# A change to a kernel

A Trainium2 kernel in raw Bass. Each change is traced through the code before it is run; then its result is given, and at the end why.

## The inputs

From the reference program:

~~~python
D_MODEL = 1024
BATCH = 1
SEQ = 1024
DEPTH = 1
MEM_LEN = 256
MLA_HEADS = 8
MLA_NOPE = 64
MLA_ROPE = 32
MLA_V = 64
MLA_Q_RANK = 256
MLA_KV_RANK = 128
FOX_HEADS = 8
FOX_HEAD_DIM = 64
MIX_WIDTH = MLA_HEADS * MLA_V + FOX_HEADS * FOX_HEAD_DIM
IN_COLS = MLA_Q_RANK + MLA_KV_RANK + MLA_ROPE + 3 * FOX_HEADS * FOX_HEAD_DIM + FOX_HEADS
X_HEADS = 4
X_HEAD_DIM = D_MODEL // X_HEADS
N_EXPERTS = 32
TOP_K = 4
D_EXPERT = D_MODEL
SWIGLU_LIMIT = 7.0
SWIGLU_ALPHA = 1.702
ROPE_THETA = 10000.0
Q_BLOCK = 128
EPS = 1e-6
kernel_name = "hymba_mla_fox_memxattn_moe"
_drawn_inputs = setup_inputs
def setup_inputs(seed: int = 0) -> dict:
    key = jax.random.key(seed)
    ks = jax.random.split(key, 32)
    f32 = jnp.float32
    L = DEPTH
    nrm = lambda k, shape, fan_in: jax.random.normal(k, shape, f32) * (fan_in ** -0.5)
    gain = lambda k, shape: 1.0 + 0.02 * jax.random.normal(k, shape, f32)
    small = lambda k, shape: 0.01 * jax.random.normal(k, shape, f32)
    return {
        "x": jax.random.normal(ks[0], (BATCH, SEQ, D_MODEL), f32),
        "mem": jax.random.normal(ks[1], (BATCH, MEM_LEN, D_MODEL), f32),
        "ln_mix": gain(ks[2], (L, D_MODEL)),
        "w_in": nrm(ks[3], (L, D_MODEL, IN_COLS), D_MODEL),
        "q_norm": gain(ks[4], (L, MLA_Q_RANK)),
        "w_q_up": nrm(ks[5], (L, MLA_Q_RANK, MLA_HEADS * (MLA_NOPE + MLA_ROPE)), MLA_Q_RANK),
        "kv_norm": gain(ks[6], (L, MLA_KV_RANK)),
        "w_kv_up": nrm(ks[7], (L, MLA_KV_RANK, MLA_HEADS * (MLA_NOPE + MLA_V)), MLA_KV_RANK),
        "b_forget": jax.random.uniform(ks[8], (L, FOX_HEADS), f32, minval=1.0, maxval=4.0),
        "g_out_mla": gain(ks[9], (L, MLA_HEADS * MLA_V)),
        "g_out_fox": gain(ks[10], (L, FOX_HEADS * FOX_HEAD_DIM)),
        "w_o": nrm(ks[11], (L, MIX_WIDTH, D_MODEL), MIX_WIDTH),
        "ln_cross": gain(ks[12], (L, D_MODEL)),
        "mem_norm": gain(ks[13], (L, D_MODEL)),
        "w_xq": nrm(ks[14], (L, D_MODEL, D_MODEL), D_MODEL),
        "w_mem_kv": nrm(ks[15], (L, D_MODEL, 2 * D_MODEL), D_MODEL),
        "w_xo": nrm(ks[16], (L, D_MODEL, D_MODEL), D_MODEL),
        "ln_ffn": gain(ks[17], (L, D_MODEL)),
        "w_router": nrm(ks[18], (L, D_MODEL, N_EXPERTS), D_MODEL),
        "b_router": small(ks[19], (L, N_EXPERTS)),
        "w_gate_up": nrm(ks[20], (L, N_EXPERTS, D_MODEL, 2 * D_EXPERT), D_MODEL),
        "b_gate_up": small(ks[21], (L, N_EXPERTS, 2 * D_EXPERT)),
        "w_down": nrm(ks[22], (L, N_EXPERTS, D_EXPERT, D_MODEL), D_EXPERT),
        "b_down": small(ks[23], (L, N_EXPERTS, D_MODEL)),
        "ln_final": gain(ks[24], (D_MODEL,)),
    }
def setup_inputs(seed=0):
    import zlib
    import numpy as np
    out = dict(_drawn_inputs(seed))
    spreads = {}
    factors = {'ln_cross': 5.987,
     'mem_norm': 4.406,
     'b_gate_up': 39.974,
     'b_down': 45.84,
     'ln_final': 8.115,
     'ln_ffn': 5.517,
     'b_router': 6.986}
    for name, (base, spread) in spreads.items():
        noise = np.random.default_rng([zlib.crc32(name.encode()), seed]).standard_normal(out[name].shape)
        drawn = base * np.exp(spread * noise) if base else spread * noise
        out[name] = __import__('jax').numpy.asarray(drawn.astype(out[name].dtype))
    for name, factor in factors.items():
        out[name] = (out[name] * factor).astype(out[name].dtype)
    return out
~~~

## The kernel

This version passes the check below. Parts that the changes do not touch are left out, as marked.

~~~python
from contextlib import ExitStack
import concourse.bass as bass
import numpy as np
from concourse import mybir
F32 = mybir.dt.float32
BF16 = mybir.dt.bfloat16
I32 = mybir.dt.int32
U32 = mybir.dt.uint32
ALU = mybir.AluOpType
ACT = mybir.ActivationFunctionType
AX = mybir.AxisListType.X
P = 128
# ... lines 13 to 16 left out
        self.full = sem(name + "_full")
        self.free = sem(name + "_free")
        self.base = 0
    def after(self, fills):
        later = object.__new__(Handoff)
        later.full, later.free, later.base = self.full, self.free, self.base + fills
# ... lines 23 to 26 left out
    S.T, S.D = x.shape[1:]
    S.NT, S.KD = S.T // P, S.D // P
    S.M = mem.shape[1]
    S.MT = S.M // P
    S.QR, S.KR, S.RO = 256, 128, 32
    S.H, S.DN, S.DV = 8, 64, 64
    S.DQ = S.DN + S.RO
    S.FW = S.H * S.DV
    S.LAT = S.QR + S.KR + S.RO + S.H
    S.IN = S.LAT + 3 * S.FW
    S.XH, S.XD = 4, S.D // 4
    S.E = w_router.shape[-1]
    S.TOP = 4
    S.CAP = 256
    S.MORE = S.T * S.TOP // (S.CAP + 1)
    S.ITEMS = S.E + S.MORE
    S.CLASSES = 6
    return S
def build(nc, S, a, out):
    T, D, NT, KD, H, FW, E, CAP = S.T, S.D, S.NT, S.KD, S.H, S.FW, S.E, S.CAP
    ctx = ExitStack()
    with ctx:
        def sem(name):
            return ctx.enter_context(nc.semaphore(name))
        base = (nc.sbuf_base + 63) // 64 * 64
# ... lines 52 to 72 left out
        g_lat, g_out = gains[:, 4 * KD:4 * KD + 3], gains[:, 4 * KD + 3:]
# ... lines 74 to 84 left out
        CN, XN, RN = 0, 16, 24
# ... lines 86 to 98 left out
        more = keep("more", [P, 4, E])
# ... lines 100 to 106 left out
        vm_t = Region(55, 63)("vm_t", [P, KD, S.M])
        w_mem_k = Region(15, 47)("w_mem_k", [P, KD, D])
        w_mem_v = Region(95, 127)("w_mem_v", [P, KD, D])
        r = Region(63, 95)
# ... lines 111 to 117 stand in the diff
        v_fox = r("v_fox", [P, NT, FW])
        r = Region(134, 207)
        w_in = r("w_in", [P, KD, S.IN])
        w_qu = r("w_qu", [P, 2, H * S.DQ])
        w_ku = r("w_ku", [P, H * 2 * S.DN])
        r = Region(15, 47)
        x_sb = Region(130, 134)("x_sb", [P, D])
        xt = r("xt", [P, KD, P])
# ... lines 126 to 149 stand in the diff
        w_o = Region(95, 127)("w_o", [P, KD, D])
        o_t = Region(127, 159)("o_t", [P, KD, T])
        r = Region(175, 191)
        prob = [r(f"prob{a_}", [P, T]) for a_ in range(2)]
# ... lines 154 to 253 left out
        d_q = scratch("d_q", [H, S.DQ, T])
        d_k = scratch("d_k", [H, S.DQ, T])
        d_fq = scratch("d_fq", [FW, T])
        d_fk = scratch("d_fk", [FW, T])
        d_cneg = scratch("d_cneg", [H, T])
# ... lines 259 to 263 left out
        bank = [ctx.enter_context(nc.psum_tensor(f"bank{b}", [P, 512], F32)) for b in range(4)]
        wide = [ctx.enter_context(nc.psum_tensor(f"wide{b}", [P, 1024], F32)) for b in range(2)]
        pt = bank[0:2]
        pp = bank[2:4]
        def bank_u(g):
            return wide[0][:, g * 512:(g + 1) * 512]
# ... lines 270 to 282 stand in the diff
        B_PAIRS = [(y, i) for y in range(2) for i in B_TILES]
        B_ROWS = (NT, NP - 1)
        B_MIX = [(NT + 2 * (n // S.MT), n // S.MT, n % S.MT) for n in range(S.XH * S.MT)]
        assert S.XH * S.MT * P == S.XH * S.M and B_MIX[-1][0] < NP - 1
# ... lines 287 to 318 left out
        ld = {n: sem("ld_" + n) for n in (
            "small", "mem", "mem_1", "w_mem_v", "w_in", "rope", "w_o", "w_xq", "w_xo",
            "w_r", "bias", "g_fin", "swapped", "last_heads")}
# ... lines 322 to 333 left out
        m_pt = [Handoff(sem, f"pt{b}") for b in range(2)]
        m_pp = [Handoff(sem, f"pp{b}") for b in range(2)]
        a_pt = [m_pt[b].after(S.MT * KD // 8) for b in range(2)]
        a_pp = [m_pp[b].after((KD // 2 + S.MT * D // 512) // 2) for b in range(2)]
# ... lines 338 to 351 left out
        a_x = Handoff(sem, "a_x")
        a_ss, a_rstd, a_lss, a_lrstd = sem("a_ss"), sem("a_rstd"), sem("a_lss"), sem("a_lrstd")
        a_xt, a_latn, a_latt = sem("a_xt"), sem("a_latn"), sem("a_latt")
        a_pu = [Handoff(sem, f"a_pu{b}") for b in range(2)]
# ... lines 356 to 363 stand in the diff
        b_s = [Handoff(sem, f"b_s{b}") for b in range(2)]
        b_low = sem("b_low")
        b_p = [sem(f"b_p{a_}") for a_ in range(2)]
        b_ptd, b_pta = sem("b_ptd"), sem("b_pta")
# ... lines 368 to 450 left out
        def apart(eng):
            eng.sem_inc(passed, 1)
# ... lines 453 to 456 left out
        def _(sp):
            def load(dst, src, s):
                sp.dma_start(dst, src).then_inc(s, 16)
# ... lines 460 to 463 left out
            for g in range(KD // 2):
                load(w_mem_k[:, :, g * 2 * P:(g + 1) * 2 * P],
                     rows(a["w_mem_kv"][0])[:, :, g * 2 * P:(g + 1) * 2 * P], mem_k_in[g])
            load(w_mem_v[:, :, :], rows(a["w_mem_kv"][0])[:, :, D:2 * D], ld["w_mem_v"])
            load(bf_row[:, :], a["b_forget"][0].partition_broadcast(P), ld["swapped"])
            load(br_row[:, :], a["b_router"][0].partition_broadcast(P), ld["swapped"])
            for c in range(2):
                for g in range(2):
                    load(swapped[g * S.DN:(g + 1) * S.DN, c, :],
                         a["const"][(1 - g) * S.DN:(2 - g) * S.DN, 2 * c * P:(2 * c + 1) * P], ld["swapped"])
            w = rows(a["w_in"][0])
            cut = S.LAT - H
            load(w_in[:, :, 0:cut], w[:, :, 0:cut], ld["w_in"])
# ... lines 477 to 483 stand in the diff
            load(sin[:, :, :], a["sin"].rearrange("(t p) c -> p t c", p=P), ld["rope"])
            def load_x(i):
# ... lines 486 to 519 stand in the diff
                for dst, src in ((q_mla, d_q), (k_mla, d_k)):
                    load(dst[:, :, :], src[bass.ds(h * 2, 2), :, :].rearrange("h d t -> d h t"), b_in[0].full)
            def mix_load(h, last=False):
                if last:
                    sp.wait_ge(b_v, 2 * HP - 1)
                load(mix_w[last][:, :, :], rows(a["w_xo"][0])[:, :, bass.ds(h * MIX, MIX)], mix_in)
# ... lines 526 to 633 left out
        def _(po):
            po.memset(ones[:, :], 1.0).then_inc(init, 1)
            po.memset(half[:, :], -0.5).then_inc(init, 1)
            def power(dst, src, n, k):
                po.tensor_scalar(dst, src, 1.0 / n, EPS, ALU.mult, ALU.add)
                po.drain()
                return po.tensor_tensor(dst, dst, half[:, 0:k], ALU.pow)
            for t in range(S.MT):
                po.wait_ge(m_ss, t + 1)
                power(mem_ss[:, 2 + t:3 + t], mem_ss[:, t:t + 1], D, 1).then_inc(m_rs, 1)
# ... lines 644 to 647 left out
            po.tensor_copy(mv[:, :, 0], pcol.to_broadcast([P, NT]))
            po.tensor_copy(ident_b[:, :], ident).then_inc(init, 1)
            po.tensor_scalar(mask_b[:, :], mask, -1.0, None, ALU.mult).then_inc(init, 1)
            po.wait_ge(ld["swapped"], 96)
# ... lines 652 to 657 stand in the diff
                apart(po)
                power(st_a[:, 6:7], st_a[:, 2:3], S.QR, 1)
                power(st_a[:, 7:8], st_a[:, 3:4], S.KR, 1).then_inc(a_lrstd, 1)
            def a_pre(i):
                po.wait_ge(a_ss, i + 1)
# ... lines 663 to 673 stand in the diff
            a_latent(NT - 1)
            barrier(po, 2)
            po.sem_inc(b_all.free, 1)
            def values_of(h, y):
                po.tensor_copy(v_now[y][:, :, :], (v_mla, v_fox)[y][:, :, bass.ds(h * P, P)]).then_inc(b_v, 1)
            def normalise(h, y):
                po.wait_ge(b_all.full, 32 * (2 * h + y + 1))
                apart(po)
# ... lines 682 to 710 left out
            def rows_of(src, hd, i, use):
                po.wait_ge(hd.free, use)
                apart(po)
                po.tensor_copy(row[:, :], src[:, bass.ds(i, 1), :].rearrange("p o c -> p (o c)")).then_inc(hd.full, 1)
            po.sem_inc(x_row.free, 1)
            po.wait_ge(c_ss, c_ss_done)
            power(rstd[:, CN:CN + 2 * NT], sums[:, CN:CN + 2 * NT], FW, 2 * NT).then_inc(c_rstd, 1)
# ... lines 718 to 783 left out
            def scatter(i):
                po.wait_ge(e_y.full, i + 1)
                apart(po)
                for hb in range(2):
                    po.indirect_dma_start(
                        out=d_sum, out_offset=bass.IndirectOffsetOnAxis(ap=sidx[:, hb:hb + 1], axis=0),
                        in_=y_sb[:, hb, :], in_offset=None,
                        bounds_check=T - 1, oob_is_err=False, compute_op=ALU.add).then_inc(e_y.free, 16)
                po.wait_ge(e_y.free, 32 * (i + 1))
                po.sem_inc(e_left, 1)
            po.sem_inc(e_left, 1)
# ... lines 795 to 823 left out
            def put_last_rows():
# ... lines 825 to 829 left out
                po.sem_inc(e_left, 1)
# ... lines 831 to 837 left out
        def _(ac):
            for t in range(S.MT):
                ac.wait_ge(mem_in[t], 16)
                ac.activation(mem_n[:, t, :], mem_sb[:, t, :], ACT.Square, accum_out=mem_ss[:, t:t + 1])
                ac.drain().then_inc(m_ss, 1)
# ... lines 843 to 851 stand in the diff
                ac.wait_ge(a_x.full, 16 * (i + 1))
# ... lines 853 to 865 stand in the diff
                ac.wait_ge(a_fz, i + 1)
                ac.activation(sq_a[:, 0:S.QR], lat[:, 0:S.QR], ACT.Square, accum_out=st_a[:, 2:3])
                ac.activation(sq_a[:, S.QR:S.QR + S.KR], lat[:, S.QR:S.QR + S.KR], ACT.Square,
                              accum_out=st_a[:, 3:4])
                ac.drain().then_inc(a_lss, 1)
                ac.activation(fz[:, 2, :], fz[:, 1, :], ACT.Exp)
# ... lines 872 to 887 stand in the diff
                for g in range(2):
                    ac.wait_ge(a_pu[g].full, 2 * i + 1)
# ... lines 890 to 911 stand in the diff
            arrive(ac)
            def b_exp(h, p, a_, first=False):
                y, i = B_PAIRS[p]
                L = P * (i + 1)
# ... lines 916 to 921 left out
                e = ac.activation(prob[a_][:, 0:L], (wide, biased)[y][a_][:, 0:L], ACT.Exp, bias=low[:, n:n + 1], scale=-1.0,
                                  accum_out=rs[:, n:n + 1])
# ... lines 924 to 926 left out
            def b_second(h, p, a_):
                y, i = B_PAIRS[p]
                if i >= 4:
                    b, k = B_PLAN[p][a_][1]
                    ac.wait_ge(b_pt[b].full, b_pt[b].base + B_PT[b] * h + k)
                    ac.activation(prob_t[0][a_][:, 4:i + 1, :].rearrange("p k t -> p (k t)"), pt[b][:, 0:(i - 3) * P],
                                  ACT.Copy).then_inc(b_pt[b].free, 1)
                    ac.drain().then_inc(b_pta, 1)
            def b_out(h, p):
# ... lines 936 to 938 left out
                ac.activation(o_t[:, bass.ds(h + y * HP, 1), i * P:(i + 1) * P].rearrange("p o t -> p (o t)"), pp[b][:, 0:P],
                              ACT.Copy).then_inc(b_po[b].free, 1)
# ... lines 941 to 963 left out
            for s in range(2):
                ac.sem_inc(mix_free[s], 16)
# ... lines 966 to 968 left out
            for hd in c_w:
                ac.sem_inc(hd.free, 1)
# ... lines 971 to 976 left out
            for hd in (x_s, *x_w):
                ac.sem_inc(hd.free, 1)
            def x_square(i):
                ac.wait_ge(x_h, i + 1)
                apart(ac)
                ac.activation(sq_c[:, :], h_res[:, bass.ds(i, 1), :].rearrange("p o c -> p (o c)"), ACT.Square,
                              accum_out=sum_now[:, :])
                ac.drain().then_inc(r_ss, 1)
            def r_rows(i):
                ac.wait_ge(r_rstd, i + 1)
                apart(ac)
                ac.activation(rn[:, bass.ds(i, 1), :].rearrange("p o c -> p (o c)"),
                              h_res[:, bass.ds(i, 1), :].rearrange("p o c -> p (o c)"), ACT.Copy,
                              scale=rstd[:, bass.ds(RN + i, 1)])
                ac.drain().then_inc(r_rn, 1)
            def x_queries(i):
                for g in range(2):
                    ac.wait_ge(x_pp[g].full, x_pp_use(g, i))
                    ac.activation(qx_t[:, 4 * g:4 * g + 4, :].rearrange("p k t -> p (k t)"), pp[g][:, :],
                                  ACT.Copy).then_inc(x_pp[g].free, 1)
                ac.drain().then_inc(x_qx, 1)
            def x_body(i, before, more=True):
                ac.wait_ge(x_nm, i + 1)
                apart(ac)
                for hh in range(S.XH):
                    e = ac.activation(px[:, hh, :], wide[0][:, hh * S.M:(hh + 1) * S.M], ACT.Exp,
                                      bias=st_x[:, 8 + hh:9 + hh], scale=xscale[:, bass.ds(i, 1)],
                                      accum_out=st_x[:, 12 + hh:13 + hh])
# ... lines 1005 to 1023 left out
            for hd in e_dn:
                ac.sem_inc(hd.free, 1)
            ac.sem_inc(e_yt, 1)
# ... lines 1027 to 1038 left out
            def rows_back(i, more_shares=0):
                ac.wait_ge(e_left, i + 1)
                ac.wait_ge(e_share, 32 * (i + 1) + more_shares)
                for g in range(4):
# ... lines 1043 to 1045 left out
                    ac.activation(y_sb[:, hb, half_d * 512:(half_d + 1) * 512], wide[1][:, b * 512:(b + 1) * 512],
                                  ACT.Copy, scale=share[:, hb:hb + 1]).then_inc(e_rows[b].free, 1)
                ac.drain().then_inc(e_y.full, 1)
            def nothing_back():
                for b in range(2):
                    ac.wait_ge(e_rows[b].full, rows_use(b, -1, 2))
                    ac.sem_inc(e_rows[b].free, 1)
# ... lines 1053 to 1057 left out
            def step(i, e, before, first=False, last=False):
                for m in range(KD):
                    ac.wait_ge(e_glu, KD * i + m + 1)
                    ac.activation(sig[m % 2][:, :], glu[m % 2][:, :], ACT.Sigmoid, scale=1.702).then_inc(e_sig, 1)
# ... lines 1062 to 1067 left out
                for m in range(KD):
# ... lines 1069 to 1071 left out
                    if last:
                        if m % 2 == 1:
                            ac.sem_inc(e_dn[b].free, 1)
                        if m % 4 == 3:
                            ac.sem_inc(e_w[4 + m // 4].free, 1)
# ... lines 1077 to 1081 left out
                    if m % 4 == 3:
                        ac.sem_inc(e_w[4 + m // 4].free, 1)
# ... lines 1084 to 1091 left out
            for b in range(2):
                ac.wait_ge(e_rows[b].free, rows_use(b, E - 1, 1) + 1)
                ac.activation(y_sb[:, 1, b * 512:(b + 1) * 512], last_rows[:, b * 512:(b + 1) * 512], ACT.Square,
                              accum_out=sum_l[:, b:b + 1])
# ... lines 1096 to 1099 left out
            further_blocks(ac, ac_further, lambda: ac.sem_inc(e_y.full, 1), lambda: squares(range(NT), 3))
        @block.tensor
        def _(pe):
# ... lines 1103 to 1106 left out
            def product(dst, parts, n=None):
                n = n or len(parts)
                for k, (l, r_) in enumerate(parts):
                    m = pe.matmul(dst, l, r_, start=(k == 0), stop=(k == n - 1))
                return m
# ... lines 1112 to 1136 left out
            for g in range(KD // 2):
                b = n % 2
                pe.wait_ge(m_pp[b].free, n // 2 + 1)
                for j in range(2):
                    c = 2 * g + j
                    m = product(pp[b][:, j * S.M:(j + 1) * S.M],
                                [(w_mem_v[:, k, c * P:(c + 1) * P], mem_t[:, k, :]) for k in range(KD)])
                m.then_inc(m_pp[b].full, 1)
                n += 1
            def turn(use, b, srcs):
# ... lines 1147 to 1153 stand in the diff
                pe.wait_ge(a_pp[b].free, a_pp[b].base + 2 * i + k)
                for kk in range(KD):
                    m = pe.matmul(pp[b][:, 0:c1 - c0], xt[:, kk, :], w_in[:, kk, c0:c1], start=kk == 0, stop=kk == KD - 1)
# ... lines 1157 to 1179 stand in the diff
                    pe.wait_ge(a_pu[g].free, 2 * i + 1)
# ... lines 1181 to 1203 stand in the diff
            arrive(pe)
            for g in range(2):
                pe.wait_ge(a_pu[g].free, 2 * NT + 1)
            pe.wait_ge(a_pc.free, NT + 1)
# ... lines 1208 to 1246 left out
            def turned_sums(h, y):
# ... lines 1248 to 1250 left out
                transposes(pt[b], [rr[:, y * NP:(y + 1) * NP]], ident).then_inc(b_pt[b].full, 1)
            long_upto = [2 * sum(i >= 4 for _, i in B_PAIRS[:p + 1]) for p in range(NP)]
            def values(h, p):
# ... lines 1254 to 1260 left out
                src = prob_t[p % 2]
# ... lines 1262 to 1317 left out
            def x_turn(i, kind):
# ... lines 1319 to 1323 left out
                for g in range(2):
                    pe.wait_ge(x_pt[g].free, x_pt_use(g, kind, i))
                    src = h_res[:, NT - 1, :] if last else row[:, :]
                    transposes(pt[g], [src[:, j * P:(j + 1) * P] for j in range(4 * g, 4 * g + 4)], ident)\
                        .then_inc(x_pt[g].full, 1)
            for n, (t, y) in enumerate(C_ITEMS):
# ... lines 1330 to 1334 left out
                for g in range(2):
                    dst, hd, use = c_place(n, g)
                    if n == C_SUMS and g == 0:
                        pe.wait_ge(c_ss, c_ss_done)
# ... lines 1339 to 1352 left out
            def x_logits(i):
                pe.wait_ge(r_rnt, i + 1)
                pe.wait_ge(x_w[0].free, x_w_use(0, "L", i))
                product(wide[1][:, 0:E], [(rn_t[:, k, :], w_r[:, k, :]) for k in range(KD)]).then_inc(x_w[0].full, 1)
# ... lines 1357 to 1403 left out
            product(listed[:, E:E + 1], [(run_all[:, :], ones_b[:, 0:1])]).then_inc(r_rank, 1)
# ... lines 1405 to 1411 left out
            product(listed[:, 4 * E:4 * E + S.CLASSES - 1], [(ones_b[:, :], over_b[:, :])]).then_inc(r_rank, 1)
# ... lines 1413 to 1451 left out
            def no_second_rows():
                for b in range(2):
                    pe.sem_inc(e_rows[b].full, 1)
# ... lines 1455 to 1580 left out
        def _(ve):
            def scaled(dst, src, g, k, w):
                return ve.tensor_tensor(dst, src.rearrange("p (k t) -> p k t", k=k),
                                        g.unsqueeze(2).to_broadcast([P, k, w]), ALU.mult)
            for hd in (*m_pt, *m_pp):
                ve.sem_inc(hd.free, 1)
# ... lines 1587 to 1603 left out
            for g in range(KD // 2):
                b = n % 2
                ve.wait_ge(m_pp[b].full, n // 2 + 1)
                ve.tensor_copy(vm_t[:, 2 * g:2 * g + 2, :].rearrange("p k t -> p (k t)"), pp[b][:, :])\
# ... lines 1608 to 1612 left out
            def x_copies_a(i):
                for g in range(2):
                    ve.wait_ge(a_pt[g].full, a_in_use(g, i))
                    scaled(xt[:, 4 * g:4 * g + 4, :], pt[g][:, :], g_mix[:, 4 * g:4 * g + 4], 4, P)\
                        .then_inc(a_pt[g].free, 1)
# ... lines 1618 to 1627 stand in the diff
                ve.tensor_scalar(fz[:, 4, :], fz[:, 0, :], -1.0, None, ALU.mult)
# ... lines 1629 to 1647 stand in the diff
                kp = lat[:, S.QR + S.KR:S.QR + S.KR + S.RO]
                c1, s1 = ci.rearrange("p o c -> p (o c)"), si.rearrange("p o c -> p (o c)")
                ve.tensor_tensor(krot[:, 0, :], kp, c1, ALU.mult)
# ... lines 1651 to 1659 stand in the diff
                ve.tensor_tensor(rot[:, 1, :, hr:], qp[:, :, 0:hr], si[:, :, hr:].to_broadcast([P, H, hr]), ALU.mult)
                ve.drain()
                ve.tensor_tensor(qp, rot[:, 0, :, :], rot[:, 1, :, :], ALU.add)
                ve.drain().then_inc(a_qk, 1)
                if more:
                    x_copies_a(i + 1)
                ve.wait_ge(a_pc.full, i + 1)
                ve.wait_ge(a_st[6].free, 16 * (i + 1))
                ve.tensor_copy(cneg_sb[:, :], bank_c[0:H, 0:P])\
                    .then_inc(a_st[6].full, 1)
                ve.tensor_tensor(rsum[:, :], rsum[:, :], fz[:, 5, :], ALU.add)
# ... lines 1671 to 1677 left out
            def row_low(h, p, a_):
# ... lines 1679 to 1682 left out
                if y == 0:
                    ve.tensor_reduce(low[:, n:n + 1], wide[a_][:, 0:L], AX, ALU.min)
                    ve.drain().then_inc(b_low, 1)
                    if p == NT - 1 and a_ == 1:
                        ve.sem_inc(b_in[0].free, 1)
                else:
# ... lines 1689 to 1695 left out
                    if p == NP - 1 and a_ == 1:
                        ve.sem_inc(b_in[1].free, 1)
                        ve.sem_inc(b_cneg.free, 1)
# ... lines 1699 to 1710 left out
            def inverse_row(h, y):
# ... lines 1712 to 1714 left out
                ve.tensor_copy(rr_row[y][:, :], pt[b][0:NP, 0:P]).then_inc(b_pt[b].free, 1)
# ... lines 1716 to 1746 left out
            ve.drain().then_inc(c_ss, 1)
            ve.wait_ge(c_rstd, 1)
            def x_copies_in(i):
# ... lines 1750 to 1754 left out
                ve.sem_inc(x_row.free, 1)
            for n, (t, y) in enumerate(C_ITEMS):
# ... lines 1757 to 1760 left out
                for g in range(2):
                    src, hd, use = c_place(n, g)
                    at_ = h_res[:, t, g * 512:(g + 1) * 512]
                    ve.wait_ge(hd.full, use)
                    ve.scalar_tensor_tensor(out=at_, in0=src, scalar=rstd[:, CN + 2 * t + y:CN + 2 * t + y + 1], in1=at_,
                                            op0=ALU.mult, op1=ALU.add).then_inc(hd.free, 1)
                ve.drain()
                if y == 1:
                    ve.sem_inc(c_h, 1)
            barrier(ve, 4)
            def x_residual(i):
                ht = h_res[:, bass.ds(i, 1), :].rearrange("p o c -> p (o c)")
                for g in range(2):
                    ve.wait_ge(x_w[g].full, x_w_use(g, "O", i))
                    cut = slice(g * 512, (g + 1) * 512)
                    ve.tensor_tensor(ht[:, cut], ht[:, cut], wide[1][:, cut], ALU.add).then_inc(x_w[g].free, 1)
                ve.drain().then_inc(x_h, 1)
            def r_copies(i):
# ... lines 1779 to 1783 left out
                if not (isinstance(i, int) and i == NT - 1):
                    ve.sem_inc(x_row.free, 1)
            def r_logits(i):
# ... lines 1787 to 1789 left out
                ve.scalar_tensor_tensor(out=lg_now[:, :], in0=wide[1][:, 0:E], scalar=rstd[:, bass.ds(RN + i, 1)],
                                        in1=br_row[:, :], op0=ALU.mult, op1=ALU.add).then_inc(x_w[0].free, 1)
# ... lines 1792 to 1860 left out
            ve.sem_inc(r_chosen, 1)
# ... lines 1862 to 1892 left out
            def indices(i, e):
                ve.wait_ge(e_pt[0].full, index_use(i))
                ve.tensor_copy(ix[:, :, :], pt[0][:, 0:4].rearrange("p (h c) -> p h c", h=2)).then_inc(e_pt[0].free, 1)
# ... lines 1896 to 1930 left out
            def step(i, e, last=False):
                follow, nxt = expert_at(i + 1), None if last else expert_at(i + 2)
                for m in range(KD):
                    b = m % 2
                    ve.wait_ge(e_gu[b].full, e_gu[b].base + 4 * i + m // 2 + 1)
                    ve.tensor_scalar(glu[b][:, :], pp[b][:, 0:CAP], b_gu[:, bass.ds(e * 2 * KD + 2 * m, 1)], 7.0,
                                     ALU.add, ALU.min).then_inc(e_glu, 1)
                    ve.tensor_scalar(lin[b][:, :], pp[b][:, CAP:2 * CAP], b_gu[:, bass.ds(e * 2 * KD + 2 * m + 1, 1)],
                                     7.0, ALU.add, ALU.min).then_inc(e_gu[b].free, 1)
                    if m % 2 == 1:
                        ve.sem_inc(e_w[m // 2].free, 1)
# ... lines 1942 to 2060 left out
def kernel(**inputs):
# ... lines 2062 to 2066 left out
    S = shapes(v["x"], v["mem"], v["w_q_up"], v["w_router"], v["w_in"])
# ... lines 2068 to 2074 left out
    S.NCONST = const.shape[1]
# ... lines 2076 to 2079 left out
    E, KD, D = S.E, S.KD, S.D
# ... lines 2081 to 2102 left out
~~~

## The check

Each version is built for the chip and then run in the instruction-level simulator with its race detector on. The run must end, and the outputs must be finite and agree with the reference within bounds. A version can fail by a data race, a semaphore race, a deadlock, NaN or inf, wrong values, a read of memory that it has not written, or a refusal by the build. The simulator fills memory that was never written with NaN and refuses most reads of bytes that still belong to an earlier tile.

## Change 1, to the kernel above

~~~diff
--- before.py
+++ after.py
@@ -111,7 +111,7 @@
         mem_sb = r("mem_sb", [P, S.MT, D])
         mem_n = r("mem_n", [P, S.MT, D])
         mem_t = r("mem_t", [P, KD, S.M])
-        mem_ss = r("mem_ss", [P, 4])
+        mem_ss = r("mem_ss", [P, 6])
         swapped = Region(127, 128)("swapped", [P, 2, P])
         r = Region(63, 95)
         v_mla = r("v_mla", [P, NT, FW])
@@ -126,24 +126,23 @@
         sq_a = r("sq_a", [P, D])
         lat = r("lat", [P, S.LAT])
         latn = r("latn", [P, 3, P])
+        kr_rows = r("kr_rows", [P, S.RO])
         lat_t = r("lat_t", [P, 3, P])
         cos = r("cos", [P, NT, S.RO])
         sin = r("sin", [P, NT, S.RO])
         st_a = r("st_a", [P, 16])
         rstd_a = r("rstd_a", [P, NT])
-        rstd_q = r("rstd_q", [P, NT])
         fz = r("fz", [P, 6, H])
         rsum = r("rsum", [P, H])
         a_end = r.at
         assert S.RO == 32
         r = Region(95, 130)
-        fq_sb = r("fq_sb", [P, FW])
-        fk_sb = r("fk_sb", [P, FW])
         q_sb = r("q_sb", [P, H, S.DQ])
-        k_sb = r("k_sb", [P, H, S.DQ])
         rot = r("rot", [P, 2, H, S.RO])
         krot = r("krot", [P, 2, S.RO])
-        st_q = [r(f"st_q{g}", [S.DQ, 4, P]) for g in range(4)]
+        st_q = [r(f"st_q{g}", [S.DQ, 4, P]) for g in range(2)]
+        st_kn = r("st_kn", [P, H // 2, P])
+        st_kr = r("st_kr", [S.RO, P])
         st_f = [r(f"st_f{g}", [P, 4, P]) for g in range(2)]
         cneg_sb = r("cneg_sb", [H, P])
         HP = H // 2
@@ -270,13 +269,17 @@
         bank_c = wide[1]
         pp2 = [wide[0][:, 0:512], wide[0][:, 512:1024]]
         SCALE = [float(S.DQ) ** -0.5, float(S.DN) ** -0.5]
-        A_ST = [(1, 2, S.DQ), (0, 3, S.DQ), (0, 5, S.DQ), (1, 4, S.DQ), (1, 1, P), (0, 2, P)]
-        A_PT = [5, 4]
+        A_ST = [(1, 1, S.DQ), (0, 2, S.DQ)]
+        A_PT = [3, 2]
+        Q0, Q1, KN, KR_, FQ, FK, CNEG = range(7)
+        A_STORES = [16, 16, 32, 16, 16, 16, 16]
         def a_in_use(b, i):
-            return a_pt[b].base + (1 if isinstance(i, int) and i == 0 else A_PT[b] * i)
-        def a_st_use(g, i, more):
+            return a_pt[b].base + 1 + A_PT[b] * i
+        def a_st_use(g, i):
             b, k, _ = A_ST[g]
-            return a_pt[b].base + A_PT[b] * i + 1 + k - (1 if g in (2, 3) and not more else 0)
+            return a_pt[b].base + A_PT[b] * i + 1 + k
+        def a_st_free(g, i):
+            return A_STORES[g] * (i + 1)
         NP = 2 * NT
         B_TILES = [6, 0, 7, 1, 5, 2, 4, 3]
         assert sorted(B_TILES) == list(range(NT))
@@ -356,8 +359,8 @@
         a_pc = Handoff(sem, "a_pc")
         a_fz, a_fl, a_logf = sem("a_fz"), sem("a_fl"), sem("a_logf")
         a_up, a_qk = sem("a_up"), sem("a_qk")
-        a_fqk = c_ss = sem("a_fqk")
-        c_ss_done = 2 * NT + 1
+        a_scaled = c_ss = sem("a_scaled")
+        c_ss_done = NT + 1
         a_st = [Handoff(sem, f"a_st{g}") for g in range(7)]
         b_in = [Handoff(sem, f"b_in{y}") for y in range(2)]
         b_cneg = Handoff(sem, "b_cneg")
@@ -477,7 +480,9 @@
             load(w_in[:, :, cut:S.LAT], w[:, :, S.IN - H:S.IN], ld["w_in"])
             load(w_in[:, :, S.LAT:S.IN], w[:, :, cut:S.IN - H], ld["w_in"])
             load(w_qu[:, :, :], rows(a["w_q_up"][0]), ld["w_in"])
-            load(w_ku[:, :], a["w_kv_up"][0], ld["w_in"])
+            for c in range(2):
+                load(w_ku[:, c * H * S.DN:(c + 1) * H * S.DN].rearrange("p (h d) -> p h d", h=H),
+                     a["w_kv_up"][0].rearrange("p (h c d) -> p c h d", h=H, c=2)[:, c, :, :], ld["w_in"])
             load(x_sb[:, :], a["x"][0, 0:P, :], a_x.full)
             barrier(sp, 1)
             load(cos[:, :, :], a["cos"].rearrange("(t p) c -> p t c", p=P), ld["rope"])
@@ -486,34 +491,40 @@
                 sp.wait_ge(a_x.free, 2 * i)
                 load(x_sb[:, :], a["x"][0, bass.ds(i * P, P), :], a_x.full)
             def store_qk(i):
-                for g in (4, 5, 0, 1, 2, 3):
+                now = bass.ds(i * P, P)
+                for g, dst in ((FQ, d_fq), (FK, d_fk)):
                     sp.wait_ge(a_st[g].full, i + 1)
-                    if g < 4:
-                        dst, h0 = (d_q, d_k)[g // 2], 4 * (g % 2)
-                        sp.dma_start(dst[h0:h0 + 4, :, bass.ds(i * P, P)].rearrange("h d t -> d h t"),
-                                     st_q[g][:, :, :]).then_inc(a_st[g].free, 16)
-                    else:
-                        dst = (d_fq, d_fk)[g - 4]
-                        sp.dma_start(dst[:, bass.ds(i * P, P)].rearrange("(c p) t -> p c t", p=P),
-                                     st_f[g - 4][:, :, :]).then_inc(a_st[g].free, 16)
-                sp.wait_ge(a_st[6].full, i + 1)
-                sp.dma_start(d_cneg[:, bass.ds(i * P, P)], cneg_sb[:, :]).then_inc(a_st[6].free, 16)
+                    sp.dma_start(dst[:, now].rearrange("(c p) t -> p c t", p=P),
+                                 st_f[g - FQ][:, :, :]).then_inc(a_st[g].free, 16)
+                sp.wait_ge(a_st[KR_].full, i + 1)
+                sp.dma_start(d_k[:, S.DN:, now].rearrange("h d t -> d h t"),
+                             st_kr[:, :].unsqueeze(1).to_broadcast([S.RO, H, P])).then_inc(a_st[KR_].free, 16)
+                sp.wait_ge(a_st[KN].full, i + 1)
+                for j in range(2):
+                    sp.dma_start(d_k.rearrange("(c j) d t -> j d c t", j=2)[j, 0:S.DN, :, now],
+                                 st_kn[j * S.DN:(j + 1) * S.DN, :, :]).then_inc(a_st[KN].free, 16)
+                for g in (Q0, Q1):
+                    sp.wait_ge(a_st[g].full, i + 1)
+                    sp.dma_start(d_q[4 * g:4 * g + 4, :, now].rearrange("h d t -> d h t"),
+                                 st_q[g][:, :, :]).then_inc(a_st[g].free, 16)
+                sp.wait_ge(a_st[CNEG].full, i + 1)
+                sp.dma_start(d_cneg[:, now], cneg_sb[:, :]).then_inc(a_st[CNEG].free, 16)
             with sp.Fori(0, NT - 1) as i:
                 load_x(i + 1)
                 store_qk(i)
             def first_heads(c0, c1, s):
                 for dst, src in ((q_mla, d_q), (k_mla, d_k)):
                     load(dst[:, :, c0:c1], src[0:2, :, c0:c1].rearrange("h d t -> d h t"), s)
-            for g in (0, 2):
-                sp.wait_ge(a_st[g].free, 16 * NT)
+            for g in (Q0, KN, KR_):
+                sp.wait_ge(a_st[g].free, a_st_free(g, NT - 1))
             sp.wait_ge(b_in[0].free, 1)
             first_heads(0, T - P, b_in[0].full)
             store_qk(NT - 1)
-            for g in (0, 2):
-                sp.wait_ge(a_st[g].free, 16 * (NT + 1))
+            for g in (Q0, KN, KR_):
+                sp.wait_ge(a_st[g].free, a_st_free(g, NT))
             first_heads(T - P, T, ld["last_heads"])
             for g in range(7):
-                sp.wait_ge(a_st[g].free, 16 * (NT + 1))
+                sp.wait_ge(a_st[g].free, a_st_free(g, NT))
             barrier(sp, 2)
             def load_mla(h):
                 sp.wait_ge(b_in[0].free, h + 1)
@@ -652,6 +663,8 @@
             po.tensor_copy(ident_x[:, :], swapped[:, 0, :]).then_inc(init, 1)
             po.tensor_scalar(mask_x[:, :], swapped[:, 1, :], -1.0, None, ALU.mult).then_inc(init, 1)
             po.tensor_tensor(before_b[:, :], tri, ident, ALU.subtract).then_inc(init, 1)
+            po.wait_ge(a_ss, 1)
+            power(mem_ss[:, 5:6], mem_ss[:, 4:5], D, 1).then_inc(a_rstd, 1)
             barrier(po, 1)
             def a_latent(i):
                 po.wait_ge(a_lss, i + 1)
@@ -663,11 +676,7 @@
                 apart(po)
                 power(st_a[:, 4:5], st_a[:, 0:1], D, 1)
                 po.drain()
-                po.tensor_scalar(st_a[:, 8:9], st_a[:, 4:5], -SCALE[1], None, ALU.mult)
-                po.drain()
-                po.tensor_copy(rstd_q[:, bass.ds(i, 1)], st_a[:, 8:9])
                 po.tensor_copy(rstd_a[:, bass.ds(i, 1)], st_a[:, 4:5]).then_inc(a_rstd, 1)
-            a_pre(0)
             with po.Fori(0, NT - 1) as i:
                 a_latent(i)
                 a_pre(i + 1)
@@ -843,9 +852,16 @@
             for t in range(S.MT):
                 ac.wait_ge(m_rs, t + 1)
                 ac.activation(mem_n[:, t, :], mem_sb[:, t, :], ACT.Copy, scale=mem_ss[:, 2 + t:3 + t]).then_inc(m_n, 1)
+            ac.wait_ge(a_x.full, 16)
+            ac.activation(wide[1][:, :], x_sb[:, :], ACT.Square, accum_out=mem_ss[:, 4:5])
+            ac.drain().then_inc(a_ss, 1)
+            ac.wait_ge(a_rstd, 1)
+            ac.activation(x_sb[:, :], x_sb[:, :], ACT.Copy, scale=mem_ss[:, 5:6])
+            ac.drain().then_inc(a_scaled, 1)
+            ac.sem_inc(a_x.free, 1)
             barrier(ac, 1)
             for g in range(7):
-                ac.sem_inc(a_st[g].free, 16)
+                ac.sem_inc(a_st[g].free, A_STORES[g])
             for hd in (a_pc, *a_pu, *b_in, b_cneg, *b_s):
                 ac.sem_inc(hd.free, 1)
             def a_pre(i):
@@ -853,13 +869,17 @@
                 ac.activation(sq_a[:, :], x_sb[:, :], ACT.Square, accum_out=st_a[:, 0:1])
                 ac.drain().then_inc(a_ss, 1)
                 ac.sem_inc(a_x.free, 1)
-            def turned_out(gs, i, more):
+            def x_scaled(i):
+                ac.wait_ge(a_rstd, i + 1)
+                apart(ac)
+                ac.activation(x_sb[:, :], x_sb[:, :], ACT.Copy, scale=rstd_a[:, bass.ds(i, 1)])
+                ac.drain().then_inc(a_scaled, 1)
+            def turned_out(gs, i):
                 for g in gs:
                     b, _, top = A_ST[g]
-                    ac.wait_ge(a_st[g].free, 16 * (i + 1))
-                    ac.wait_ge(a_pt[b].full, a_st_use(g, i, more))
-                    dst = (*st_q, *st_f)[g]
-                    ac.activation(dst[:, :, :], pt[b][0:top, :].rearrange("p (h t) -> p h t", h=4),
+                    ac.wait_ge(a_st[g].free, a_st_free(g, i))
+                    ac.wait_ge(a_pt[b].full, a_st_use(g, i))
+                    ac.activation(st_q[g][:, :, :], pt[b][0:top, :].rearrange("p (h t) -> p h t", h=4),
                                   ACT.Copy).then_inc(a_pt[b].free, 1)
                     ac.drain().then_inc(a_st[g].full, 1)
             def a_main(i, more):
@@ -872,16 +892,15 @@
                 ac.drain()
                 ac.activation(fz[:, 3, :], fz[:, 2, :], ACT.Ln, bias=1.0).then_inc(a_fl, 1)
                 ac.wait_ge(a_pp[1].full, a_pp[1].base + 2 * i + 1)
-                apart(ac)
-                ac.activation(fq_sb[:, :], pp[1][:, :], ACT.Copy, scale=rstd_q[:, bass.ds(i, 1)])\
+                ac.wait_ge(a_st[FQ].free, a_st_free(FQ, i))
+                ac.activation(st_f[0].rearrange("p c t -> p (c t)"), pp[1][:, :], ACT.Copy, scale=-SCALE[1])\
                     .then_inc(a_pp[1].free, 1)
-                ac.drain().then_inc(a_fqk, 1)
+                ac.drain().then_inc(a_st[FQ].full, 1)
                 ac.wait_ge(a_pp[0].full, a_pp[0].base + 2 * i + 2)
-                apart(ac)
-                ac.activation(fk_sb[:, :], pp[0][:, :], ACT.Copy, scale=rstd_a[:, bass.ds(i, 1)])\
+                ac.wait_ge(a_st[FK].free, a_st_free(FK, i))
+                ac.activation(st_f[1].rearrange("p c t -> p (c t)"), pp[0][:, :], ACT.Copy)\
                     .then_inc(a_pp[0].free, 1)
-                ac.drain().then_inc(a_fqk, 1)
-                turned_out((4,), i, more)
+                ac.drain().then_inc(a_st[FK].full, 1)
                 if more:
                     a_pre(i + 1)
                 hq = H // 2
@@ -890,22 +909,20 @@
                     ac.activation(q_sb[:, hq * g:hq * (g + 1), :],
                                   bank_u(g)[:, 0:hq * S.DQ].rearrange("p (h c) -> p h c", h=hq),
                                   ACT.Copy, scale=-SCALE[0]).then_inc(a_pu[g].free, 1)
-                for g in range(2):
-                    ac.wait_ge(a_pu[g].full, 2 * i + 2)
-                    kv = bank_u(g).rearrange("p (h c) -> p h c", h=hq)
-                    ac.activation(k_sb[:, hq * g:hq * (g + 1), 0:S.DN], kv[:, :, 0:S.DN], ACT.Copy)
-                    ac.activation(
-                        v_mla[:, bass.ds(i, 1), hq * g * S.DV:hq * (g + 1) * S.DV].rearrange(
-                            "p o (h c) -> p (o h) c", h=hq),
-                        kv[:, :, S.DN:], ACT.Copy).then_inc(a_pu[g].free, 1)
                 ac.drain().then_inc(a_up, 1)
-                turned_out((5, 0, 1), i, more)
+                ac.wait_ge(a_pu[0].full, 2 * i + 2)
+                ac.wait_ge(a_st[KN].free, a_st_free(KN, i))
+                ac.activation(st_kn.rearrange("p c t -> p (c t)"), bank_u(0), ACT.Copy).then_inc(a_pu[0].free, 1)
+                ac.drain().then_inc(a_st[KN].full, 1)
+                ac.wait_ge(a_pu[1].full, 2 * i + 2)
+                ac.activation(v_mla[:, bass.ds(i, 1), :].rearrange("p o c -> p (o c)"), bank_u(1), ACT.Copy)\
+                    .then_inc(a_pu[1].free, 1)
+                if more:
+                    x_scaled(i + 1)
+                turned_out((Q0, Q1), i)
                 ac.wait_ge(a_pp[1].full, a_pp[1].base + 2 * i + 2)
-                apart(ac)
                 ac.activation(v_fox[:, bass.ds(i, 1), :].rearrange("p o c -> p (o c)"), pp[1][:, :],
-                              ACT.Copy, scale=rstd_a[:, bass.ds(i, 1)]).then_inc(a_pp[1].free, 1)
-                turned_out((2, 3), i, more)
-            a_pre(0)
+                              ACT.Copy).then_inc(a_pp[1].free, 1)
             with ac.Fori(0, NT - 1) as i:
                 a_main(i, True)
             a_main(NT - 1, False)
@@ -1147,7 +1164,7 @@
                 pe.wait_ge(a_pt[b].free, use)
                 return transposes(pt[b], srcs, ident).then_inc(a_pt[b].full, 1)
             def x_in(i):
-                pe.wait_ge(a_x.full, 16 * (i + 1))
+                pe.wait_ge(a_scaled, i + 1)
                 for b in range(2):
                     turn(a_in_use(b, i), b, [x_sb[:, j * P:(j + 1) * P] for j in range(4 * b, 4 * b + 4)])
             def project(i, b, k, c0, c1, between={}):
@@ -1157,23 +1174,23 @@
                     if kk in between:
                         between[kk]()
                 m.then_inc(a_pp[b].full, 1)
-            def turn_heads(gs, i, more):
-                for g in gs:
-                    src = (q_sb, q_sb, k_sb, k_sb, fq_sb, fk_sb)[g]
-                    srcs = [src[:, 4 * (g % 2) + j, :] if g < 4 else src[:, j * P:(j + 1) * P] for j in range(4)]
-                    turn(a_st_use(g, i, more), A_ST[g][0], srcs)
-            def turn_queries(i, more):
+            def features(i, b, k, c0):
+                pe.wait_ge(a_pp[b].free, a_pp[b].base + 2 * i + k)
+                for c in range(FW // P):
+                    m = product(pp[b][:, c * P:(c + 1) * P],
+                                [(w_in[:, kk, c0 + c * P:c0 + (c + 1) * P], xt[:, kk, :]) for kk in range(KD)])
+                m.then_inc(a_pp[b].full, 1)
+            def turn_queries(i):
                 pe.wait_ge(a_qk, i + 1)
-                turn_heads((0, 1), i, more)
+                for g in (Q0, Q1):
+                    turn(a_st_use(g, i), A_ST[g][0], [q_sb[:, 4 * g + j, :] for j in range(4)])
             def a_tile(i, more):
                 pe.wait_ge(a_xt, i + 1)
                 project(i, 0, 1, 0, S.LAT)
-                project(i, 1, 1, S.LAT, S.LAT + FW)
+                features(i, 1, 1, S.LAT)
                 pe.wait_ge(a_latn, i + 1)
-                turn(a_pt[0].base + A_PT[0] * i + 2, 0, [latn[:, j, :] for j in range(3)])
-                project(i, 0, 2, S.LAT + FW, S.LAT + 2 * FW)
-                pe.wait_ge(a_fqk, 2 * i + 1)
-                turn_heads((4,), i, more)
+                turn(a_pt[0].base + A_PT[0] * i + 2, 0, [*(latn[:, j, :] for j in range(3)), kr_rows[:, :]])
+                features(i, 0, 2, S.LAT + FW)
                 pe.wait_ge(a_latt, i + 1)
                 hq = H // 2
                 for g in range(2):
@@ -1181,23 +1198,23 @@
                     w = hq * S.DQ
                     product(bank_u(g)[:, 0:w], [(lat_t[:, kk, :], w_qu[:, kk, g * w:(g + 1) * w]) for kk in range(2)])\
                         .then_inc(a_pu[g].full, 1)
-                pe.wait_ge(a_fqk, 2 * i + 2)
-                turn_heads((5,), i, more)
                 def keys_up():
-                    for g in range(2):
-                        pe.wait_ge(a_pu[g].free, 2 * i + 2)
-                        product(bank_u(g), [(lat_t[:, 2, :], w_ku[:, g * 512:(g + 1) * 512])]).then_inc(a_pu[g].full, 1)
-                project(i, 1, 2, S.LAT + 2 * FW, S.IN, {0: keys_up, 5: lambda: turn_queries(i, more)})
+                    pe.wait_ge(a_pu[0].free, 2 * i + 2)
+                    for c in range(H // 2):
+                        m = product(bank_u(0)[:, c * P:(c + 1) * P], [(w_ku[:, c * P:(c + 1) * P], lat_t[:, 2, :])])
+                    m.then_inc(a_pu[0].full, 1)
+                    pe.wait_ge(a_pu[1].free, 2 * i + 2)
+                    product(bank_u(1), [(lat_t[:, 2, :], w_ku[:, 512:1024])]).then_inc(a_pu[1].full, 1)
+                project(i, 1, 2, S.LAT + 2 * FW, S.IN, {0: keys_up, 5: lambda: turn_queries(i)})
                 if more:
                     x_in(i + 1)
                 pe.wait_ge(a_logf, i + 1)
                 pe.wait_ge(a_pc.free, i + 1)
                 product(bank_c[0:H, 0:P], [(fz[:, 5, :], tri), (rsum[:, :], ones[:, :])]).then_inc(a_pc.full, 1)
-                turn_heads((2, 3), i, more)
             x_in(0)
             arrive(pe)
             pe.wait_ge(init, 8)
-            pe.wait_ge(ld["w_in"], 80)
+            pe.wait_ge(ld["w_in"], 96)
             with pe.Fori(0, NT - 1) as i:
                 a_tile(i, True)
             a_tile(NT - 1, False)
@@ -1618,10 +1635,8 @@
                 ve.drain().then_inc(a_xt, 1)
                 ve.sem_inc(a_x.free, 1)
             def a_tile(i, more):
-                ve.wait_ge(a_rstd, i + 1)
                 ve.wait_ge(a_pp[0].full, a_pp[0].base + 2 * i + 1)
-                ve.tensor_scalar(lat[:, :], pp[0][:, 0:S.LAT], rstd_a[:, bass.ds(i, 1)], None, ALU.mult)\
-                    .then_inc(a_pp[0].free, 1)
+                ve.tensor_copy(lat[:, :], pp[0][:, 0:S.LAT]).then_inc(a_pp[0].free, 1)
                 ve.drain()
                 ve.tensor_tensor(fz[:, 0, :], lat[:, S.LAT - H:S.LAT], bf_row[:, :], ALU.add)
                 ve.drain()
@@ -1629,19 +1644,6 @@
                 ve.drain()
                 ve.tensor_tensor(fz[:, 1, :], fz[:, 0, :], fz[:, 4, :], ALU.min)
                 ve.drain().then_inc(a_fz, 1)
-                ve.wait_ge(a_lrstd, i + 1)
-                ve.tensor_scalar(latn[:, 0:2, :].rearrange("p k c -> p (k c)"), lat[:, 0:S.QR], st_a[:, 6:7], None,
-                                 ALU.mult)
-                ve.tensor_scalar(latn[:, 2, :], lat[:, S.QR:S.QR + S.KR], st_a[:, 7:8], None, ALU.mult)
-                ve.drain().then_inc(a_latn, 1)
-                ve.wait_ge(a_fl, i + 1)
-                ve.tensor_scalar(fz[:, 4, :], fz[:, 0, :], 0.0, None, ALU.min)
-                ve.drain()
-                ve.tensor_tensor(fz[:, 5, :], fz[:, 4, :], fz[:, 3, :], ALU.subtract)
-                ve.drain().then_inc(a_logf, 1)
-                ve.wait_ge(a_pt[0].full, a_pt[0].base + A_PT[0] * i + 2)
-                scaled(lat_t[:, :, :], pt[0][:, 0:3 * P], g_lat, 3, P).then_inc(a_pt[0].free, 1)
-                ve.drain().then_inc(a_latt, 1)
                 ci = cos[:, bass.ds(i, 1), :]
                 si = sin[:, bass.ds(i, 1), :]
                 hr = S.RO // 2
@@ -1651,9 +1653,24 @@
                 ve.tensor_tensor(krot[:, 1, 0:hr], kp[:, hr:], s1[:, 0:hr], ALU.mult)
                 ve.tensor_tensor(krot[:, 1, hr:], kp[:, 0:hr], s1[:, hr:], ALU.mult)
                 ve.drain()
+                ve.tensor_tensor(kr_rows[:, :], krot[:, 0, :], krot[:, 1, :], ALU.add)
+                ve.wait_ge(a_lrstd, i + 1)
+                ve.tensor_scalar(latn[:, 0:2, :].rearrange("p k c -> p (k c)"), lat[:, 0:S.QR], st_a[:, 6:7], None,
+                                 ALU.mult)
+                ve.tensor_scalar(latn[:, 2, :], lat[:, S.QR:S.QR + S.KR], st_a[:, 7:8], None, ALU.mult)
+                ve.drain().then_inc(a_latn, 1)
+                ve.wait_ge(a_fl, i + 1)
+                ve.tensor_scalar(fz[:, 4, :], fz[:, 0, :], 0.0, None, ALU.min)
+                ve.drain()
+                ve.tensor_tensor(fz[:, 5, :], fz[:, 4, :], fz[:, 3, :], ALU.subtract)
+                ve.drain().then_inc(a_logf, 1)
+                ve.wait_ge(a_pt[0].full, a_pt[0].base + A_PT[0] * i + 2)
+                scaled(lat_t[:, :, :], pt[0][:, 0:3 * P], g_lat, 3, P)
+                ve.drain().then_inc(a_latt, 1)
+                ve.wait_ge(a_st[KR_].free, a_st_free(KR_, i))
+                ve.tensor_copy(st_kr[:, :], pt[0][0:S.RO, 3 * P:4 * P]).then_inc(a_pt[0].free, 1)
+                ve.drain().then_inc(a_st[KR_].full, 1)
                 ve.wait_ge(a_up, i + 1)
-                ve.tensor_tensor(k_sb[:, :, S.DN:], krot[:, 0:1, :].to_broadcast([P, H, S.RO]),
-                                 krot[:, 1:2, :].to_broadcast([P, H, S.RO]), ALU.add)
                 qp = q_sb[:, :, S.DN:]
                 ve.tensor_tensor(rot[:, 0, :, :], qp, ci.to_broadcast([P, H, S.RO]), ALU.mult)
                 ve.tensor_tensor(rot[:, 1, :, 0:hr], qp[:, :, hr:], si[:, :, 0:hr].to_broadcast([P, H, hr]), ALU.mult)
~~~

### Trace

1. Hunks in order.
- `mem_ss` grows from 4 to 6 columns.
- Arena A gains `kr_rows` and loses `rstd_q`. `fq_sb`, `fk_sb`, `k_sb` and two `st_q` go; `st_kn` and `st_kr` come.
- `a_fqk` becomes `a_scaled`, and `c_ss_done` becomes NT+1.
- SP: `w_ku` loads in two pieces; stores and `first_heads` waits change.
- Pool: rstd of tile 0 goes through `mem_ss`; `rstd_q` goes.
- ACT: a prologue square into `wide[1]`, in-place scaling of `x_sb`, direct copies into `st_f`, `st_kn`, `v_mla`.
- PE: `features`, a fourth transpose source, `keys_up`, and a w_in wait of 96.
- VE: the `lat` scale goes, key rotation moves up, `st_kr` is copied from PSUM.

2. `mem_ss`: `mem_sb`, `mem_n` and `mem_t` take 8 KiB each, so 24 KiB + 24 bytes from 63 KiB is far below 95. `v_fox` overlays it (79 to 95), but ACT writes `v_fox` only after its own prologue, where `mem_ss[:, 5:6]` is last read.

3. Space. Region(95,130): `q_sb` 3072, `rot` 2048, `krot` 256, two `st_q` 4096, `st_kn` 2048, `st_kr` 512, two `st_f` 4096, `cneg_sb` 512 bytes; it shrinks. Arena A grows by 128 − 64 bytes from 15 KiB. Uses of `a_end` are left out; the growth is small.

4. Does the pt[0] count still close? With A_PT[0]=3, x_in(0) uses base+1, latn base+2, Q1 base+0+1+2 = base+3, x_in(1) base+4. For i=3: latn 11, Q1 12, x_in(4) 13. Last tile: latn 23, Q1 24 = 3·8. Frees per tile: `x_copies_a`, the `st_kr` copy and the Q1 copy, three. `lat_t` no longer frees, which is right because `st_kr` reads the same bank afterwards. pt[1]: x 1, Q0 2, x 3, ending at 16 = 2·8. The old totals were 5·NT and 4·NT, so the constants keep their meaning. The later `b_pt` bases are left out.

5. `a_pp`: pp[0] has lat at 2i+1 and FK at 2i+2; pp[1] has FQ at 2i+1 and v at 2i+2. Each has one free on ACT or VE. `a_pu`: queries 2i+1 on both; keys on 0 and values on 1 at 2i+2. The end is 1+16 = 17, meeting `2 * NT + 1`.

6. Prologue: can it lock? SP issues the x_sb load before `barrier(sp, 1)`. ACT waits `a_x.full` 16, squares, increments `a_ss`. Pool, after init and the swapped load, waits `a_ss` 1 and increments `a_rstd`, also before its barrier. ACT scales and increments `a_scaled`; PE's `x_in(0)` waits 1. No cycle. The square goes to `wide[1]`, not `sq_a`, whose bytes at 15 to 47 KiB still belong to `w_mem_k`. An fp32 ScalarE write to PSUM is legal by the Trainium skill's PSUM page. The first later writer of bank_c, PE, waits `a_pc.free` 1, which ACT raises after its drain.

7. Does a reload of `x_sb` race with the in-place scale? SP waits `a_x.free` 2(i+1). For i=0, ACT gives 1 and VE gives 1 in `x_copies_a(0)`, which follows PE's reads, which follow `a_scaled`. For i=4, ACT's increment in `a_pre(4)` comes before `x_scaled(4)`, but the tenth increment can only be VE's, since `a_pre(5)` needs the load itself. Ordered.

8. `a_rstd`: Pool gives 1 in the prologue and one per `a_pre(i+1)`, so tile i+1 reaches i+2, what `x_scaled(i+1)` waits for. Column i+1 of `rstd_a` is written by the incrementing copy. Column 0 is never written; do readers remain? VE's `lat` scale and all three ACT scales on it are gone, and `x_scaled` starts at 1. `st_a[:, 0:1]` is rewritten only after ACT's wait on `a_rstd`.

9. `a_scaled` ends at 1+7 = 8; `c_ss` adds one, giving NT+1 = 9.

10. Layouts. `features` gives [128 features, 128 tokens] per chunk, matching `"(c p) t -> p c t"`. Four groups run in sequence in one bank at disjoint columns; a later start clears bits and not data, so finished groups survive (Trainium skill, PSUM page). `w_ku` becomes keys (h d) in 0:512 and values in 512:1024. Key chunk c holds heads 2c and 2c+1 on partition halves; the store's `"(c j) d t -> j d c t"` with j puts partition j·64+d at head 2c+j. `st_kr` broadcasts over H into rows 64 to 95. Values land h·64+d, as `v_mla` had.

11. The transpose of `kr_rows` is [128,32] to [32,128] at columns 384 to 511, read as `pt[0][0:S.RO, 3 * P:4 * P]`. The helper body is left out; it already serves widths 128, 96 and NP, and mixed widths are not visible. `kr_rows` is written by VE before the `a_latn` drain. Its next write follows VE's wait for the full transpose.

12. Is there a cycle in the loop? PE: `keys_up` waits for ACT's query copies; the queries' turn at kk=5 waits `a_qk`, which needs `a_up`, raised before ACT waits for keys. VE's `st_kr` wait needs store i−1, which SP issues before its next load. `x_in(i+1)` waits `a_scaled` i+2, raised before ACT turns to Q0 and Q1. pt[0] at 3i+4 needs ACT's Q1 copy, whose full mark precedes it on PE. VE's `x_copies_a(i+1)` needs only `x_in(i+1)`. No cycle; the last tile skips the x parts.

13. Store counters: KN starts at 32 and gains 32 per tile by two DMAs. Waiting 32(i+1) needs both complete, since the next pair is issued only after ACT refills. `first_heads` waits 32·8 for KN and 16·8 for Q0 and KR, which covers every source of heads 0 and 1 in tiles 0 to 6, then the NT values for the last.

14. w_in loads: three for w_in, one w_qu, two w_ku, six times 16 = 96, the new wait. VE reads `cos` earlier in the tile; the rope wait is not among a_tile's printed lines, so the move passes none.

15. Values: scaling x before projection replaces the row scale afterwards on lat, fq, fk and v_fox. `-SCALE[1]` stays on FQ. Equal algebra, all fp32.

16. Operand forms: `st_f[0].rearrange`, `st_kn.rearrange` and `d_k.rearrange` are applied without a slice. The classes are left out; nothing printed forbids it, and it remains a small build risk.

17. Every count and layout closed. The riskiest new access is the in-place scale of `x_sb` against the next load, closed by `sp.wait_ge(a_x.free, 2 * i)` with VE's increment last. The expectation is that the version passes, with small doubt over unseen helpers.

Verdict before the run: it passes the check (chance of passing: 84 in 100).

### Result

The version passed the check. It also gave the right result on a Trainium2 chip.

## Why change 1 passed

A near version failed with a data race:

~~~text
PsumBankConflict: PSUM bank conflict (core 0): Activation READ(bank1) and the earlier PE WRITE(bank1) both use PSUM bank 1, partitions 0-31, and nothing orders them: the earlier instruction is PE instruction #283 and engine Activation is only synchronized with PE instructions through #269.
Prior Instruction I-3281 :  PE Matmult out=[dt.float32@bank1_set+384:[[512, 128], [1, 128]]] in=[dt.float32@const_49_set:[[641, 128], [1, 128]], dt.float32@x_sb_92_set+896:[[1024, 128], [1, 128]]] start_tensor_calc=True stop_tensor_calc=True is_transpose=True tile_size=(128, 128) tile_position=(0, 0)  update:S[pt1_full]++1
[cut]
~~~

From that version to this one:

~~~diff
--- before.py
+++ after.py
@@ -275,5 +275,5 @@
         A_STORES = [16, 16, 32, 16, 16, 16, 16]
         def a_in_use(b, i):
-            return a_pt[b].base + (1 if isinstance(i, int) and i == 0 else A_PT[b] * i)
+            return a_pt[b].base + 1 + A_PT[b] * i
         def a_st_use(g, i):
             b, k, _ = A_ST[g]
~~~

`pt[1]` could most easily have broken. The change removes the key-head turns `(2, 3)`, which the old `a_tile` issued after `x_in(i + 1)`. Now each tile's x turn follows its last head turn, so its place is `a_pt[b].base + 1 + A_PT[b] * i`.

On `pt[1]`, relative to base, x_in(0) is use 1, Q0 of tile 0 is use 2 and x_in(1) is use 3. Free reaches 3 only when ACT's Q0 copy completes.

The near version kept `A_PT[b] * i`, so x_in(1) waited for 2, which the x copy of tile 0 already supplies. PE could then overwrite the bank while ACT read the Q0 turn.

The message fits: an Activation read of bank1 against a PE transpose of `x_sb` at +896, the eighth chunk, with `pt1_full` incremented. The ACT instruction is likely the Q0 copy in `turned_out`, since the printed message does not show it. Its wait on full reaches back only to the Q0 turn.

In the kernel before the change the same expression was right, because the two key turns came after x_in. The code's use count decides the case. The Trainium skill's PSUM page adds that two engines on one bank and quadrant collide in hardware. The near version on a chip: not run.

The trace in hindsight. The forecast was right. Step 4 decided it: it numbered the uses of both banks, with `pt[1]` as x 1, Q0 2, x 3 and 16 at the end, and `pt[0]` reaching 24. Those counts recompute. One detail of step 8 is false: of the three removed ACT scales only those of `fk_sb` and `v_fox` read `rstd_a`, while that of `fq_sb` read `rstd_q`; its conclusion that column 0 of `rstd_a` has no reader left still holds. Step 11 (the transpose helper's body), step 14 (no rope wait in the printed lines), step 16 (tensor classes) and the later `b_pt` bases in step 4 rested on left-out lines. The pass settles the build doubt of step 16 and the transpose widths of step 11. The named riskiest access, the in-place scale of `x_sb`, was ordered as step 7 said, but the near version broke at the count of step 4.

To carry over. When a change removes or moves uses of a shared PSUM bank around a prefetch turn, renumber every use on that bank in issue order and confirm that each wait on free names the copy of the use just before it. A formula with a special first trip may have held only because of the turns that followed it.
